# A change to a kernel

A Trainium2 kernel in Tile. Each change is traced through the code before it is run; then its result is given, and at the end why.

## The inputs

From the reference program:

~~~python
D_MODEL = 1024
BATCH = 1
SEQ = 512
DEPTH = 2
GRID_W = 64
CTX_LEN = 256
N_BRANCH = 3
N_MOD = 6
ATTN_HEADS = D_MODEL // 256
ATTN_HD = 64
ATTN_VD = 2 * ATTN_HD
ATTN_W = ATTN_HEADS * ATTN_VD
QBLOCK = 128
ROPE_BASE = 10000.0
ROPE_AXIS_DIM = ATTN_HD // 2
ROPE_FREQS = ROPE_AXIS_DIM // 2
LAMBDA_INIT_BASE = 0.8
LAMBDA_INIT_AMP = 0.6
LAMBDA_INIT_RATE = 0.3
POOL_WINDOWS = (2, 4, 8, 16)
POOL_GROUPS = len(POOL_WINDOWS)
POOL_W = D_MODEL // 2
POOL_GC = POOL_W // POOL_GROUPS
HYENA_W = D_MODEL // 2
HYENA_ORDER = 2
HYENA_SHORT = 3
HYENA_BANDS = 16
HYENA_EMB = 2 * HYENA_BANDS + 1
HYENA_FFN = 64
HYENA_FAST_DECAY = 0.3
HYENA_SLOW_DECAY = 1.5
HYENA_TARGET = 1e-2
FFN_HIDDEN = -(-(8 * D_MODEL) // (3 * 256)) * 256
Q0 = 0
K0 = Q0 + ATTN_W
V0 = K0 + ATTN_W
P0 = V0 + ATTN_W
H0 = P0 + POOL_W
G0 = H0 + (HYENA_ORDER + 1) * HYENA_W
IN_W = G0 + N_BRANCH * D_MODEL
EPS = 1e-6
kernel_name = 'hybrid_diffattn_pool_hyena_dit'
~~~

The reference program's inputs, by name, type and shape:

~~~text
x: float32 [1, 512, 1024]
c: float32 [1, 1024]
ctx: float32 [1, 256, 1024]
c_ctx: float32 [1024]
w_mod: float32 [2, 1024, 6144]
b_mod: float32 [2, 6144]
norm1_g: float32 [2, 1024]
norm2_g: float32 [2, 1024]
w_in: float32 [2, 1024, 6656]
lam_qk: float32 [2, 4, 64]
subln_g: float32 [2, 128]
w_attn_o: float32 [2, 512, 1024]
w_pool: float32 [2, 4, 128, 128]
pool_scale: float32 [2, 512]
w_pool_o: float32 [2, 512, 1024]
w_short: float32 [2, 3, 1536]
b_short: float32 [2, 1536]
hf_w1: float32 [2, 33, 64]
hf_b1: float32 [2, 64]
hf_freq1: float32 [2, 64]
hf_w2: float32 [2, 64, 64]
hf_b2: float32 [2, 64]
hf_freq2: float32 [2, 64]
hf_w3: float32 [2, 64, 2048]
hy_bias: float32 [2, 2, 512]
w_hy_o: float32 [2, 512, 1024]
w_out: float32 [2, 1024, 1024]
w_ffn_in: float32 [2, 1024, 5632]
w_ffn_out: float32 [2, 2816, 1024]
final_g: float32 [1024]
~~~

## The kernel

This version passes the check below. Parts that the changes do not touch are left out, as marked.

~~~python
import math
from contextlib import ExitStack
import numpy as np
import concourse.bass as bass
import concourse.tile as tile
from concourse import mybir
from concourse._compat import with_exitstack
F32 = mybir.dt.float32
F32R = mybir.dt.float32r
AF = mybir.ActivationFunctionType
ALU = mybir.AluOpType
AX = mybir.AxisListType
P = 128
D = 1024
L = 512
C = 256
T = L + C
KD = 8
FH = 22
HEADS = 4
EPS = 1e-6
WIN = (2, 4, 8, 16)
PADC = 8
MAGIC = 12582912.0
INV2PI = 0.15915494309189535
PI_LO = 3.1415925
# ... lines 27 to 30 left out
NCOL = 121
FFN_PARTS = ((6, 6, 5, 5), (8, 7, 7))
GF = (((1, 1, 0), (0, 1, 1)) * 3 + ((1, 1, 1), (1, 2, 2)), ((2, 1, 2), (2, 1, 2), (2, 1, 2), (2, 2, 2)))
GF0 = (2, 0)
def constants():
# ... lines 36 to 49 left out
    rope = np.zeros((P, 2, L), f)
# ... lines 51 to 53 left out
        rope[p, 0] = np.cos(a)
        rope[p, 1] = np.sin(a) * (-1.0 if (q % 32) < 16 else 1.0)
# ... lines 56 to 61 left out
    bands = np.linspace(1e-4, 15, 16, dtype=np.float64).astype(f)
    q0 = 0
    for n, base in ((L, 0), (C, L)):
        t01 = np.linspace(0.0, 1.0, n, dtype=np.float64).astype(f)
        tr = np.arange(n, dtype=f)
        an = (f(2.0 * math.pi) * tr)[:, None] * bands[None, :] / f(n)
        zz = np.concatenate([t01[:, None], np.cos(an), np.sin(an)], -1).astype(f)
        ex = np.exp(-t01[:, None] * deltas[None, :]).astype(f)
        nb = n // P
        z[:, 0, base:base + n] = zz.T
# ... lines 72 to 74 left out
        for m in range(-nb, nb):
            if m >= 0:
                v = ex[128 * m:128 * (m + 1)]
            else:
                t = 128 * (-m) - np.arange(P)
                v = np.where((t < n)[:, None], ex[np.minimum(t, n - 1)], 0.0)
            i = m + nb
            dec[q0 + i // 2, :, i % 2, :] = v
        q0 += nb
    c["zt"] = z
    c["dec"] = np.ascontiguousarray(dec.reshape(6, P, 2, 4, P).transpose(0, 3, 1, 2, 4))
# ... lines 86 to 108 left out
    def tiles(w, n):
        k, m = w.shape[1] // P, w.shape[2] // n
        return np.ascontiguousarray(w.reshape(-1, k, P, m, n).transpose(0, 3, 2, 1, 4)).reshape(-1, m, P, k * n)
# ... lines 112 to 122 left out
def build(ctx: ExitStack, tc: tile.TileContext, io: dict, out: bass.AP, dbg=None):
    nc = tc.nc
    V, A, PE, SP, G = nc.vector, nc.scalar, nc.tensor, nc.sync, nc.gpsimd
    cst = ctx.enter_context(tc.tile_pool(name="cst", bufs=1))
    sm = ctx.enter_context(tc.tile_pool(name="sm", bufs=4))
    wp = ctx.enter_context(tc.tile_pool(name="wp", bufs=2))
    keep = ctx.enter_context(tc.tile_pool(name="keep", bufs=1))
    dr = ctx.enter_context(tc.tile_pool(name="dr", bufs=1, space=bass.MemoryType.DRAM))
    uid = [0]
    def nm(s):
        uid[0] += 1
        return f"{s}{uid[0]}"
    ph = {}
    def phase(name, **tags):
        st = ExitStack()
        ph["pool"] = st.enter_context(tc.tile_pool(name=name, bufs=1, reuse_waits="tile"))
        ph["tags"] = tags
        return st
    def PT(tag, n, shape, dt=F32):
        size, cnt = ph["tags"][tag]
        assert int(np.prod(shape[1:])) * 4 <= size, (tag, n, shape)
        return ph["pool"].tile(shape, dt, tag=tag, name=nm(n), bufs=cnt)
    def TA(n, dt=F32R, shape=None):
        return keep.tile(shape or [P, T], dt, tag="a", name=nm(n), bufs=16)
    def TH(n, dt=F32):
        return keep.tile([P, T], dt, tag="h", name=nm(n), bufs=8)
    def TP(n, dt=F32, shape=None):
        return PT("p", n, shape or [P, min(ph["tags"]["p"][0] // 4, T)], dt)
    def TB(n, dt=F32, shape=None):
        return PT("b", n, shape or [P, 512], dt)
    def FB(tag, n, dt=F32, shape=None):
        return PT(tag if tag in ph["tags"] else "b", n, shape or [P, 512], dt)
    def SM(n, w, bufs=4):
        return sm.tile([P, w], F32, tag=f"sm{w}x{bufs}", name=nm(n), bufs=bufs)
    def CT(n, shape, dt=F32):
        return cst.tile(shape, dt, tag=n, name=n)
    ps = {}
    def open_psum(layer):
        st = ExitStack()
        ps["pool"] = st.enter_context(tc.tile_pool(name=f"ps{layer}", bufs=4, space=bass.MemoryType.PSUM))
        ps["layer"] = layer
        return st
    def PX(n="x"):
        return ps["pool"].tile([P, 512], F32, tag="x", name=nm(n), bufs=4)
    LAT, CTX = (0, L), (L, C)
    HALF = ((0, 256), (256, 256))
    class Acc:
        def __init__(self, rng):
            self.rng = rng
            if ps["layer"] == 0:
                t = ps["pool"].tile([P, 1024], F32, tag="d", name=nm("d"), bufs=2)
                self.aps = [t[:, c:c + n] for c, n in rng]
                end = rng[-1][0] + rng[-1][1]
                self.whole = [(t[:, rng[0][0]:end], rng[0][0], end - rng[0][0])]
            else:
                t = ps["pool"].tile([P, 512], F32, tag="d", name=nm("d"), bufs=4)
                self.aps = [t[:, c:c + n] if c < L else PX("dx")[:, 0:n] for c, n in rng]
                self.whole = [(a, c, n) for a, (c, n) in zip(self.aps, rng)]
        def segs(self):
            return [(a, c, n) for a, (c, n) in zip(self.aps, self.rng)]
        def pieces(self):
            return self.whole
    def split_to(hi, lo, src):
        A.copy(hi, src)
        V.tensor_tensor(out=lo, in0=src, in1=hi.bitcast(F32), op=ALU.subtract)
    ahead = [0]
    def units(src, K, mts, xs, rng, evict):
        per = 2 if K <= 4 else 1
        def step(m):
            n = K * per * P
            raw = wp.tile([P, 1024], F32, tag="wr", name=nm("wr"), bufs=3)
            SP.dma_start(out=raw[:, 0:n], in_=src(m))
            wh = wp.tile([P, 1024], F32R, tag="wh", name=nm("wh"), bufs=2)
            wl = wp.tile([P, 1024], F32R, tag="wl", name=nm("wl"), bufs=2)
# ... lines 197 to 199 left out
            for j in range(per):
                acc = Acc(rng)
                for k in range(K):
                    for pi, (w, xi) in enumerate(((wh, 0), (wh, 1), (wl, 0))):
                        c0 = (k * per + j) * P
                        for o, c, nn in acc.segs():
                            PE.matmul(o, w[:, c0:c0 + P], x[k][xi][:, c:c + nn],
                                      start=(k == 0 and pi == 0), stop=(k == K - 1 and pi == 2))
                evict(m + j, acc)
        return [lambda m=m: step(m) for m in mts]
    def rstd(src, n, inv_n, name):
        t = SM(name + "t", n)
        V.tensor_scalar(out=t[:], in0=src, scalar1=inv_n, scalar2=EPS, op0=ALU.mult, op1=ALU.add)
        s = SM(name + "s", n)
        A.activation(s[:], t[:], AF.Sqrt)
        r = SM(name + "r", n)
        V.reciprocal(r[:], s[:])
        q = SM(name + "q", n)
        V.tensor_tensor(out=q[:], in0=r[:], in1=r[:], op=ALU.mult)
        V.tensor_tensor(out=q[:], in0=q[:], in1=t[:], op=ALU.mult)
        V.tensor_scalar(out=q[:], in0=q[:], scalar1=-0.5, scalar2=1.5, op0=ALU.mult, op1=ALU.add)
        r2 = SM(name + "z", n)
        V.tensor_tensor(out=r2[:], in0=r[:], in1=q[:], op=ALU.mult)
        return r2
    def spread(r, j0, n):
        dg = TB("dg")
        for j in range(n):
            V.tensor_scalar(out=dg[:, j * P:(j + 1) * P], in0=ident[:], scalar1=r[:, j0 + j:j0 + j + 1],
                            scalar2=None, op0=ALU.mult)
        o = PX("sp")
        PE.matmul(o[:, 0:n * P], ones[:], dg[:, 0:n * P], start=True, stop=True)
        return o[:, 0:n * P]
    def sumsq_add(st, hk, c0, n):
        cs = slice(c0, c0 + n)
        if c0 not in st:
            st[c0] = keep.tile([P, L], F32, tag="ssq", name=nm("ssq"), bufs=2)
            A.activation(st[c0][:, 0:n], hk[:, cs], AF.Square)
        else:
            sq = TB("sq")
            A.activation(sq[:, 0:n], hk[:, cs], AF.Square)
            V.tensor_tensor(out=st[c0][:, 0:n], in0=st[c0][:, 0:n], in1=sq[:, 0:n], op=ALU.add)
    def stats(src, n):
        o = PX("st")
        for j in range(n):
            PE.matmul(o[:, j:j + 1], src[:, j * P:(j + 1) * P], ones[:, 0:1], start=True, stop=True)
        return o[:, 0:n]
    def norm_range(hs, st, rng, g, sh, a):
        c0, n = rng
        s = 0 if c0 < L else 1
        r = rstd(stats(st[c0], n // P), n // P, 1.0 / D, "n")
        b = spread(r, 0, n // P)
        cs = slice(c0, c0 + n)
        for k in range(KD):
            if len(a) <= k:
                a.append((TA("ah"), TA("al")))
            hi, lo = a[k]
            t = TB("nt")
            V.scalar_tensor_tensor(out=t[:, 0:n], in0=hs[k][:, cs], scalar=g[s][:, k:k + 1], in1=b,
                                   op0=ALU.mult, op1=ALU.mult)
            A.activation(hi[:, cs], t[:, 0:n], AF.Identity, bias=sh[s][:, k:k + 1])
            V.scalar_tensor_tensor(out=lo[:, cs], in0=t[:, 0:n], scalar=sh[s][:, k:k + 1],
                                   in1=hi[:, cs].bitcast(F32), op0=ALU.add, op1=ALU.subtract)
    cols = [CT(f"cols{l}", [P, NCOL]) for l in range(2)]
    mods = [CT(f"mod{l}", [P, 48, 2]) for l in range(2)]
    cact = CT("cact", [P, 8, 2])
    def first_norm(hs, more):
        o = PX("mo")
        ov = o[:, 0:16].rearrange("p (m v) -> p m v", v=2)
        acc = [[TB("ma") for _ in range(2)] for _ in range(2)]
        big = PT("kl", "xt", [P, 3, 1024])
        xt = [big[:, i] for i in range(3)] + [PT("u", "xt", [P, 1024])[:] for _ in range(2)]
        xt.append(PT("kc", "xt", [P, 1024])[:])
        ss = SM("ss", 24)
        sr = SM("sr", 6)
        for i in range(8):
            if i == 2:
                for j in range(6):
                    src = io["x"][0, j * P:(j + 1) * P] if j < 4 else io["ctx"][0, (j - 4) * P:(j - 3) * P]
                    SP.dma_start(out=xt[j], in_=src)
            hv = [TA("wm", F32, [P, 512]) for _ in range(2)]
            for h in range(2):
                SP.dma_start(out=hv[h][:], in_=io["w_mod_first"][0, 8 + i, :, h * 512:(h + 1) * 512])
            src = io["w_mod"][0][i * P:(i + 1) * P, 0:1024]
            if i < 7:
                t = PT("y", "wm", [P, 1024]) if i < 4 else wp.tile([P, 1024], F32, tag="wr", name=nm("wr"), bufs=3)
                SP.dma_start(out=t[:], in_=src)
                rows = [t[:, 0:512], t[:, 512:1024]]
            else:
                rows = [PT("mh", "wm", [P, 512])[:] for _ in range(2)]
                for h in range(2):
                    SP.dma_start(out=rows[h], in_=src[:, h * 512:(h + 1) * 512])
            for k in range(8):
                PE.matmul(ov[:, i, :], hv[k // 4][:, (k % 4) * P:(k % 4 + 1) * P], cact[:, k, :],
                          start=(k == 0), stop=(k == 7))
            for v in range(2):
                for h in range(2):
                    if i == 0:
                        V.tensor_scalar(out=acc[v][h][:], in0=rows[h], scalar1=cact[:, i, v:v + 1], scalar2=None,
                                        op0=ALU.mult)
                    else:
                        V.scalar_tensor_tensor(out=acc[v][h][:], in0=rows[h], scalar=cact[:, i, v:v + 1],
                                               in1=acc[v][h][:], op0=ALU.mult, op1=ALU.add)
            if i == 2:
                for j in range(6):
                    sq = ps["pool"].tile([P, 1024], F32, tag="d", name=nm("d"), bufs=2)
                    for q in range(4):
                        qs = slice(q * 256, q * 256 + 256)
                        A.activation(sq[:, qs], xt[j][:, qs], AF.Square, accum_out=ss[:, j * 4 + q:j * 4 + q + 1])
            if i == 2:
                V.tensor_reduce(out=sr[:], in_=ss[:].rearrange("p (j q) -> p j q", q=4), axis=AX.X, op=ALU.add)
                r = rstd(sr[:], 6, 1.0 / D, "n")
                for j in range(6):
                    V.tensor_scalar(out=xt[j], in0=xt[j], scalar1=r[:, j:j + 1], scalar2=None, op0=ALU.mult)
                for k in range(8):
                    tp = Acc([LAT, CTX])
                    for j in range(6):
                        ap, c0, _ = tp.segs()[j // 4]
                        PE.transpose(ap[:, j * P - c0:(j + 1) * P - c0], xt[j][:, k * P:(k + 1) * P], ident[:])
                    for ap, c0, n in tp.pieces():
                        A.copy(hs[k][:, c0:c0 + n], ap)
        for v in range(2):
            for m in range(8):
                PE.matmul(o[:, 16 + v * 8 + m:17 + v * 8 + m], acc[v][m // 4][:, (m % 4) * P:(m % 4 + 1) * P],
                          ones[:, 0:1], start=True, stop=True)
        for v in range(2):
            V.tensor_tensor(out=mods[0][:, 8:16, v], in0=ov[:, :, v], in1=cols[0][:, R_BM + 8:R_BM + 16],
# ... lines 326 to 330 left out
        for k in range(8):
            hi, lo = TA("ah"), TA("al")
            for s, (c0, n) in enumerate((LAT, CTX)):
# ... lines 334 to 337 left out
                V.tensor_tensor(out=lo[:, cs], in0=hs[k][:, cs], in1=hi[:, cs].bitcast(F32), op=ALU.subtract)
            a.append((hi, lo))
        return a
    def mod_steps(l, n, nv):
        for hf in range(2):
            acc = [FB("fl", "ma") for _ in range(nv)]
            for k in range(8):
# ... lines 345 to 347 left out
                for v in range(nv):
                    sc = cact[:, k, v:v + 1]
                    if k == 0:
                        V.tensor_scalar(out=acc[v][:], in0=raw[:], scalar1=sc, scalar2=None, op0=ALU.mult)
                    else:
                        V.scalar_tensor_tensor(out=acc[v][:], in0=raw[:], scalar=sc, in1=acc[v][:],
                                               op0=ALU.mult, op1=ALU.add)
                if k < 7:
                    yield False, nv
            o = PX("mo")
            for v in range(nv):
                for m in range(4):
                    PE.matmul(o[:, v * 4 + m:v * 4 + m + 1], acc[v][:, m * P:(m + 1) * P], ones[:, 0:1],
                              start=True, stop=True)
            m0 = n * 8 + hf * 4
            for v in range(nv):
                V.tensor_tensor(out=mods[l][:, m0:m0 + 4, v], in0=o[:, v * 4:v * 4 + 4],
                                in1=cols[l][:, R_BM + m0:R_BM + m0 + 4], op=ALU.add)
            yield True, nv
    background = []
    whole = [True]
    def step():
        while background:
            try:
                whole[0], cost = next(background[0])
                return cost
            except StopIteration:
                background.pop(0)
        return None
    def pump(n=1):
        while n > 0:
            c = step()
            if c is None:
                return
            n -= c
    def settle():
        while not whole[0]:
            step()
    def finish(n=0):
        while len(background) > n and step() is not None:
            pass
    def norm_cols(l, which, nv):
        sc = 1 if which == 0 else 4
        r = R_N1 if which == 0 else R_N2
        g, sh = [], []
        for v in range(nv):
            t = CT(nm(f"g{l}{which}{v}"), [P, 8])
            V.scalar_tensor_tensor(out=t[:], in0=mods[l][:, sc * 8:sc * 8 + 8, v], scalar=1.0,
                                   in1=cols[l][:, r:r + 8], op0=ALU.add, op1=ALU.mult)
            s = CT(nm(f"s{l}{which}{v}"), [P, 8])
            V.tensor_copy(s[:], mods[l][:, (sc - 1) * 8:sc * 8, v])
            g.append(t)
            sh.append(s)
        return g, sh
    HY0 = dict(fm=(3072, 4), mh=(3072, 2), b=(2048, 10), y=(4096, 4), w=(4096, 1), u=(6144, 2),
               kl=(14336, 1), kc=(6144, 1))
    HY1 = dict(fm=(2048, 4), b=(2048, 13), y=(4096, 4), u=(6144, 2), kl=(14336, 2))
    psum = open_psum(0)
    pst = phase("hyena0", **HY0)
    SP.dma_start(out=cact[:], in_=io["cc"])
    SP.dma_start(out=cols[0][:], in_=io["cols"][0])
    ident = CT("ident", [P, P])
    SP.dma_start(out=ident[:], in_=io["ident"])
    ones = CT("ones", [P, P])
    V.memset(ones[:], 1.0)
    A.activation(cact[:], cact[:], AF.Silu)
    dfth, dftl, idfth, idftl = (CT(n, [P, 2, P], F32R) for n in ("dfth", "dftl", "idfth", "idftl"))
    idft = CT("idft", [P, 2, P])
    sgn = CT("sgn", [P, 2])
    def transforms():
        dft = TB("dftraw")
        SP.dma_start(out=dft[:, 0:256], in_=io["dft"].rearrange("p r f -> p (r f)"))
        SP.dma_start(out=idft[:], in_=io["idft"])
        SP.dma_start(out=sgn[:], in_=io["sgn"])
        split_to(dfth[:].rearrange("p r f -> p (r f)"), dftl[:].rearrange("p r f -> p (r f)"), dft[:, 0:256])
        split_to(idfth[:], idftl[:], idft[:])
    def sin_of(dst, src, b, f):
        w = src.shape[1]
        x, t = FB("fx", "sx")[:, 0:w], FB("fx", "sn")[:, 0:w]
        V.tensor_scalar(out=x, in0=src, scalar1=b, scalar2=f, op0=ALU.add, op1=ALU.mult)
        V.tensor_scalar(out=t, in0=x, scalar1=INV2PI, scalar2=MAGIC, op0=ALU.mult, op1=ALU.add)
        V.tensor_scalar(out=t, in0=t, scalar1=-MAGIC, scalar2=None, op0=ALU.add)
        for cc in (C1, C2, C3):
            V.scalar_tensor_tensor(out=x, in0=t, scalar=-cc, in1=x, op0=ALU.mult, op1=ALU.add)
        V.tensor_scalar(out=x, in0=x, scalar1=PI_LO, scalar2=-PI_LO, op0=ALU.min, op1=ALU.max)
        A.activation(dst, x, AF.Sin)
    def mlp_steps(l, res):
        W = T if l == 0 else L
        rng = [LAT, CTX] if l == 0 else [LAT]
        z = [FB("fx", "z", F32, [P, W]) if l else PT("fm", "z", [P, W]) for _ in range(2)]
        for d in range(2):
            SP.dma_start(out=z[d][0:33, 0:W], in_=io["zt"][:, d, 0:W])
# ... lines 440 to 442 left out
        SP.dma_start(out=w12[64:128, 1, :], in_=io["hf_w2"][l])
        w3 = PT("w", "w3", [P, 2, 512])
        cl = cols[l]
        yield False, 0
        h = z
        for i in range(2):
            acc = [(PX("ml")[:, 0:n], c0, n) for c0, n in rng]
            for d in range(2):
                rs = slice(64 * d, 64 * d + 64)
                ks = rs if i else slice(0, 33)
                for o, c0, nn in acc:
                    PE.matmul(o[rs, :], w12[ks, i, :], h[d][ks, c0:c0 + nn], start=True, stop=True)
            hn = FB("fx", "fh", F32, [P, W]) if l else PT("fm", "fh", [P, W])
            for o, c0, nn in acc:
                sin_of(hn[:, c0:c0 + nn], o, cl[:, R_HF + 2 * i:R_HF + 1 + 2 * i],
                       cl[:, R_HF + 1 + 2 * i:R_HF + 2 + 2 * i])
            h = [hn, hn]
            if i == 0:
                for d in range(2):
                    SP.dma_start(out=w3[64 * d:64 * d + 64].rearrange("p o c -> p (o c)"),
                                 in_=io["hf_w3"][l][:, d * 1024:(d + 1) * 1024])
            yield False, 5
        hh, hl = PT("mh", "fhh", [P, W], F32R), PT("mh", "fhl", [P, W], F32R)
        res.append((hh, hl, w3))
        split_to(hh[:, 0:W], hl[:, 0:W], h[0][:, 0:W])
        yield False, 1
    def w3_cols(mlp, cg):
        w = FB("fl", "w3s", F32R, [P, 2, 2, P])
        src = mlp[2][:, :, cg * P:(cg + 1) * P]
        A.copy(w[:, 0], src)
        V.tensor_tensor(out=w[:, 1], in0=src, in1=w[:, 0].bitcast(F32), op=ALU.subtract)
        return w
    def filter_steps(l, mlp, cg, lat, rinv, seg_out):
        hh, hl, _ = mlp
        w3 = w3_cols(mlp, cg)
        nb = 4 if lat else 2
        base = 0 if lat else L
        q0 = 0 if lat else 4
        cc = slice(cg * P, cg * P + P)
        acc = FB("fl", "fa", shape=[P, 2, 2, P])
        af = acc[:].rearrange("p b o c -> p (b o c)")
        pairs = [-4, -2, 2, 0] if lat else [-2, 0]
        G = {}
        def seg(dl, cur, cb, pr, pb):
            K, done = seg_out(dl + nb - 1)
            for r in range(2):
                V.scalar_tensor_tensor(
                    out=K[:, :, r, :],
                    in0=cur[1 - r][:, cb * 256:cb * 256 + 256].rearrange("p (o c) -> p o c", o=2),
                    scalar=sgn[:, r:r + 1],
                    in1=pr[r][:, pb * 256:pb * 256 + 256].rearrange("p (o c) -> p o c", o=2),
                    op0=ALU.mult, op1=ALU.add)
            done()
# ... lines 496 to 553 left out
    def spectra(l, mlp, cg, lat):
        rinv = SM("rinv", 2, bufs=8)
        K = PT("kl" if lat else "kc", "K", [P, 7 if lat else 3, 2, 2, P])
        for _ in filter_steps(l, mlp, cg, lat, rinv[:], lambda i: (K[:, i], lambda: None)):
            pass
        return K, rinv
    rinv1 = CT("rinv1", [P, 4, 2])
    ksp = dr.tile([4, P, 7, 512], F32, name="ksp")
    def spectra_steps():
        res = []
        yield from mlp_steps(1, res)
        def place(cg, i):
            t = FB("fx", "K", F32, [P, 2, 2, P])
            return t, lambda: SP.dma_start(out=ksp[cg, :, i, :], in_=t[:].rearrange("p o r c -> p (o r c)"))
        for cg in range(4):
            yield from filter_steps(1, res[0], cg, True, rinv1[:, cg, :], lambda i, cg=cg: place(cg, i))
        yield True, 0
    def forward(vh, vl, nb):
        u = PT("u", "U", [P, 3, nb, P])
        w = nb * P
        for r in range(2):
            o = PX("ur")
            PE.matmul(o[:, 0:w], dfth[:, r, :], vh[:, 0:w], start=True, stop=False)
            PE.matmul(o[:, 0:w], dfth[:, r, :], vl[:, 0:w], start=False, stop=False)
            PE.matmul(o[:, 0:w], dftl[:, r, :], vh[:, 0:w], start=False, stop=True)
            A.copy(u[:, 1 + r].rearrange("p b c -> p (b c)"), o[:, 0:w])
            if r == 1:
                A.activation(u[:, 0].rearrange("p b c -> p (b c)"), o[:, 0:w], AF.Copy, scale=-1.0)
        return u
# ... lines 583 to 597 left out
    class Conv:
        def __init__(self, l, mlp, cg, lat):
            self.l, self.mlp, self.cg, self.lat = l, mlp, cg, lat
            self.nb = 4 if lat else 2
            self.w = self.nb * P
            self.base = 0 if lat else L
            self.ready = False
        def filt(self):
            if not self.ready:
                if self.l:
                    self.K, self.rinv = PT("kl", "K", [P, 7, 2, 2, P]), rinv1[:, self.cg, :]
                    SP.dma_start(out=self.K[:].rearrange("p i o r c -> p (i o r c)"),
                                 in_=ksp[self.cg].rearrange("p i f -> p (i f)"))
                else:
                    self.K, self.rinv = spectra(self.l, self.mlp[0], self.cg, self.lat)
                self.ready = True
        def start(self, v, x1, x2):
# ... lines 615 to 627 left out
            self.U = forward(vh, vl, nb)
        def first(self):
            self.y = spectral(self.K, 0, self.U, self.nb)
        def middle(self):
# ... lines 632 to 641 left out
            V.tensor_tensor(out=z[:, 0:w], in0=o[:, 0:w], in1=self.xt[:, 0:w], op=ALU.mult)
            zh, zl = TB("zh", F32R), TB("zl", F32R)
            split_to(zh[:, 0:w], zl[:, 0:w], z[:, 0:w])
            self.U = forward(zh, zl, nb)
        def second(self):
            nb, w = self.nb, self.w
            ds = slice(self.base, self.base + w)
            y = spectral(self.K, 1, self.U, nb)
            o = PX("yo")
            for i in range(nb):
                for r in range(2):
                    PE.matmul(o[:, i * P:(i + 1) * P], y[:, i, r, :], idft[:, r, :], start=(r == 0), stop=(r == 1))
            V.scalar_tensor_tensor(out=self.x2[:, ds], in0=o[:, 0:w], scalar=self.rinv[:, 1:2],
                                   in1=self.x2[:, ds], op0=ALU.mult, op1=ALU.mult)
    swap = list(range(16, 32)) + list(range(0, 16))
    def layer(l, a, hs, pst, prepare):
        last = l == 1
        cx = not last
        W = T if cx else L
        cl = cols[l]
        rng = [LAT, CTX] if cx else [LAT]
        cuts = [LAT, CTX] if cx else list(HALF)
        streams = [False, True] if cx else [True]
        win = lambda m: io["w_in"][l, m]
        mlp = []
        convs = [Conv(l, mlp, cg, lat) for cg in range(4) for lat in streams]
        if l:
            hsp = dr.tile([KD, P, T], F32, name=f"hsp{l}")
# ... lines 670 to 673 left out
        ysp = dr.tile([4, P, T], F32, name=f"ysp{l}")
        gsp = dr.tile([24, P, T], F32, name=f"gsp{l}")
        def gate(mt, acc):
            g = TP("gt") if "p" in ph["tags"] else TH("gt")
            for o, c0, nn in acc.pieces():
                A.activation(g[:, c0:c0 + nn], o, AF.Sigmoid)
            SP.dma_start(out=gsp[mt - 28, :, 0:W], in_=g[:, 0:W])
        gates = units(win, 8, range(28, 52), a, rng, gate)
        def fill(n):
            for _ in range(n):
                if gates:
                    gates.pop(0)()
        fm = {}
        def short(mt, acc):
            j = mt - 16
            y = TH("x2") if j >= 8 else PT("fm", "fm", [P, W])
            for o, c0, nn in acc.pieces():
                A.activation(y[:, c0:c0 + nn], o, AF.Identity, scale=cl[:, R_WS + 12 + j:R_WS + 13 + j],
                             bias=cl[:, R_BS + j:R_BS + j + 1])
            for tap, (a0, b0) in ((0, (1, 0)), (24, (0, 1))):
                for o, c0, nn in acc.segs():
                    V.scalar_tensor_tensor(out=y[:, c0 + a0:c0 + nn - b0], in0=o[:, b0:nn - a0],
                                           scalar=cl[:, R_WS + tap + j:R_WS + tap + j + 1],
                                           in1=y[:, c0 + a0:c0 + nn - b0], op0=ALU.mult, op1=ALU.add)
            fm[j] = y
        def hin(cg):
            for u in units(win, 8, [16 + cg, 20 + cg, 24 + cg], a, rng, short):
                u()
        hin(0)
        ahead[0] = 3000
        prepare(mlp)
        convs[0].filt()
        fill(GF0[l])
        convs[0].start(fm[0], fm[4], fm[8])
        for i, u in enumerate(convs):
            nxt = convs[i + 1] if i + 1 < len(convs) else None
            u.first()
            fill(GF[l][i][0])
            u.middle()
            if nxt:
                nxt.filt()
                if nxt.cg != u.cg:
                    hin(nxt.cg)
                nxt.start(fm[nxt.cg], fm[4 + nxt.cg], fm[8 + nxt.cg])
            fill(GF[l][i][1])
            u.second()
            if nxt is None or nxt.cg != u.cg:
                SP.dma_start(out=ysp[u.cg, :, 0:W], in_=u.x2[:, 0:W])
            fill(GF[l][i][2])
        pst.close()
        pst = phase(f"att{l}", qz=(4 * W, 4), kv=(4 * T, 8), aw=(4 * T, 4), pp=(4 * (W + 24), 5), at=(2048, 6),
                    b=(2048, 6 if cx else 11), rope=(2048, 2), pw=(512, 3))
        rope = [PT("rope", "rope", [P, L]) for _ in range(2)]
        for i in range(2):
            SP.dma_start(out=rope[i][:], in_=io["rope"][:, i, :])
        qkv = [{} for _ in range(HEADS)]
        qz = [[PT("qz", "qz", [P, W], F32R) for _ in range(2)] for _ in range(2)]
        for m in range(2):
            for t in qz[m]:
                G.memset(t[64 - 64 * m:128 - 64 * m, :].bitcast(F32), 0.0)
        def roped(mt, acc):
            segs = acc.segs()
            o = segs[0][0]
            sw, t1 = TB("sw"), TB("rt")
            V.stream_shuffle(out=sw[:], in_=o, mask=swap)
            V.tensor_tensor(out=sw[:], in0=sw[:], in1=rope[1][:], op=ALU.mult)
            V.tensor_tensor(out=t1[:], in0=o, in1=rope[0][:], op=ALU.mult)
            V.tensor_tensor(out=t1[:], in0=t1[:], in1=sw[:], op=ALU.add)
            src = [(t1, 0, L)] + ([(segs[1][0], L, C)] if len(segs) > 1 else [])
            if mt < 4:
                for t, c0, n in src:
                    for m in range(2):
                        rs = slice(64 * m, 64 * m + 64)
                        split_to(qz[m][0][rs, c0:c0 + n], qz[m][1][rs, c0:c0 + n], t[rs, 0:n])
            else:
                hi, lo = PT("kv", "kh", [P, T], F32R), PT("kv", "kl", [P, T], F32R)
                for t, c0, n in src:
                    split_to(hi[:, c0:c0 + n], lo[:, c0:c0 + n], t[:, 0:n])
                qkv[mt % 4]["k"] = (hi, lo)
        def vtok(mt, acc):
            hi, lo = PT("kv", "vth", [P, T], F32R), PT("kv", "vtl", [P, T], F32R)
            for v, c0, n in acc.segs():
                vf = TB("vf")
                A.copy(vf[:, 0:n], v)
                o = PX("vtp")
                for j in range(n // P):
                    PE.transpose(o[:, j * P:(j + 1) * P], vf[:, j * P:(j + 1) * P], ident[:])
                split_to(hi[:, c0:c0 + n], lo[:, c0:c0 + n], o[:, 0:n])
            qkv[mt % 4]["v"] = (hi, lo)
        def qkv_units(h):
            return (units(win, 8, [8 + h], a, [LAT, CTX], vtok) + units(win, 8, [4 + h], a, [LAT, CTX], roped)
                    + units(win, 8, [h], a, rng, roped))
        def weights(h, q0, lat):
            kh, kl = qkv[h]["k"]
            qs = slice(q0, q0 + P)
            sl = [PX("s"), PX("s")] if lat else None
            sct = PX("sc")
            scs = [sct[:, m * 256:m * 256 + 256] for m in range(2)]
            for m in range(2):
                qh, ql = qz[m]
                for pi, (x, y) in enumerate(((qh, kh), (qh, kl), (ql, kh))):
                    kw = dict(start=(pi == 0), stop=(pi == 2))
                    if lat:
                        PE.matmul(sl[m][:], x[:, qs], y[:, 0:L], **kw)
                    PE.matmul(scs[m], x[:, qs], y[:, L:T], **kw)
            mx = SM("mx", 8, bufs=6)
            V.tensor_reduce(out=mx[:, 0:2], in_=sct[:].rearrange("p (m k) -> p m k", m=2), axis=AX.X, op=ALU.max)
            if lat:
                for m in range(2):
                    V.tensor_reduce(out=mx[:, 2 + m:3 + m], in_=sl[m][:], axis=AX.X, op=ALU.max)
                V.tensor_tensor(out=mx[:, 0:2], in0=mx[:, 0:2], in1=mx[:, 2:4], op=ALU.max)
            V.tensor_scalar(out=mx[:, 4:6], in0=mx[:, 0:2], scalar1=-0.125, scalar2=None, op0=ALU.mult)
            su = SM("su", 8, bufs=6)
            ec = TB("ec")
            el = []
            for m in range(2):
                A.activation(ec[:, m * 256:m * 256 + 256], scs[m], AF.Exp, scale=0.125, bias=mx[:, 4 + m:5 + m],
                             accum_out=su[:, m:m + 1])
                if lat:
                    e = TB("el")
                    A.activation(e[:], sl[m][:], AF.Exp, scale=0.125, bias=mx[:, 4 + m:5 + m],
                                 accum_out=su[:, 2 + m:3 + m])
                    el.append(e)
            if lat:
                V.tensor_tensor(out=su[:, 0:2], in0=su[:, 0:2], in1=su[:, 2:4], op=ALU.add)
            V.reciprocal(su[:, 4:6], su[:, 0:2])
            V.tensor_tensor(out=su[:, 6:7], in0=su[:, 5:6], in1=nlam[:, l:l + 1], op=ALU.mult)
            aw = PT("aw", "aw", [P, T])
            for e0, e1, c0, nn in (([(el[0][:], el[1][:], 0, L)] if lat else [])
                                   + [(ec[:, 0:256], ec[:, 256:512], L, C)]):
                A.activation(aw[:, c0:c0 + nn], e0, AF.Copy, scale=su[:, 4:5])
                V.scalar_tensor_tensor(out=aw[:, c0:c0 + nn], in0=e1, scalar=su[:, 6:7],
                                       in1=aw[:, c0:c0 + nn], op0=ALU.mult, op1=ALU.add)
            return aw
        def values(h, aws, q0, ot):
            lat = q0 < L
            vh, vl = qkv[h]["v"]
            kts = list(range(6)) if lat else [4, 5]
            ats = []
            for kt in kts[::2]:
                o = PX("at")
                for j in range(2):
                    for i in range(2):
                        c = (j * 2 + i) * P
                        PE.transpose(o[:, c:c + P], aws[i][:, (kt + j) * P:(kt + j + 1) * P], ident[:])
                ah, al = PT("at", "ath", [P, 512], F32R), PT("at", "atl", [P, 512], F32R)
                split_to(ah[:], al[:], o[:])
                ats += [(ah, al, 0), (ah, al, 256)]
            o = PX("av")
            n = 0
            for kt, (ah, al, c) in zip(kts, ats):
                ks = slice(kt * P, (kt + 1) * P)
                for x, y in ((vh, ah), (vh, al), (vl, ah)):
                    PE.matmul(o[:, 0:256], x[:, ks], y[:, c:c + 256], start=(n == 0), stop=(n == 3 * len(kts) - 1))
                    n += 1
            A.copy(ot[:, q0:q0 + 256], o[:, 0:256])
        def sub_stats(ot):
            o = PX("st")
            for c0, n in rng:
                sq = TB("osq")
                A.activation(sq[:, 0:n], ot[:, c0:c0 + n], AF.Square)
                for j in range(n // P):
                    PE.matmul(o[:, c0 // P + j:c0 // P + j + 1], sq[:, j * P:(j + 1) * P], ones[:, 0:1],
                              start=True, stop=True)
            return rstd(o[:, 0:W // P], W // P, 1.0 / P, "o")
        def sub_norm(ot, r):
            for c0, n in rng:
                b = spread(r, c0 // P, n // P)
                cs = slice(c0, c0 + n)
                V.scalar_tensor_tensor(out=ot[:, cs], in0=ot[:, cs], scalar=subg[:, l:l + 1], in1=b,
                                       op0=ALU.mult, op1=ALU.mult)
        LP = PADC + L + PADC
        PB = LP + C + PADC
        mixed = []
        def pool(mt, acc):
            g = mt - 12
            u, n1, n2 = (PT("pp", "pu", [P, PB if cx else LP]) for _ in range(3))
            for c0, n in ((0, PADC), (PADC + L, PADC)) + (((LP + C, PADC),) if cx else ()):
                V.memset(u[:, c0:c0 + n], 0.0)
            places = [(PADC, 0, L)] + ([(LP, L, C)] if cx else [])
            for (o, c0, nn), (pc, _, _) in zip(acc.segs(), places):
                A.copy(u[:, pc:pc + nn], o)
            cur, lo, hi = u, 0, LP + C + PADC if cx else LP
            s = 1
            while s < WIN[g]:
                nx = n2 if cur is n1 else n1
                h0 = s // 2 if s > 1 else 1
# ... lines 861 to 868 left out
            for pc, c0, nn in places:
# ... lines 870 to 872 left out
                V.scalar_tensor_tensor(out=pt[:, c0:c0 + nn], in0=cur[:, pc:pc + nn], scalar=1.0 / WIN[g],
                                       in1=u[:, pc:pc + nn], op0=ALU.mult, op1=ALU.subtract)
            p_h, p_l = PT("pp", "ph", [P, W], F32R), PT("pp", "pq", [P, W], F32R)
            split_to(p_h[:, 0:W], p_l[:, 0:W], pt[:, 0:W])
            wt = PT("pw", "wpr", [P, P])
            SP.dma_start(out=wt[:], in_=io["w_pool"][l, g])
            wh, wl = PT("pw", "wph", [P, P], F32R), PT("pw", "wpl", [P, P], F32R)
            split_to(wh[:], wl[:], wt[:])
            ac = Acc(rng)
            for o, c0, nn in ac.segs():
                for pi, (x, y) in enumerate(((wh, p_h), (wh, p_l), (wl, p_h))):
                    PE.matmul(o, x[:], y[:, c0:c0 + nn], start=(pi == 0), stop=(pi == 2))
            mx = TH("mx")
            for o, c0, nn in ac.pieces():
                A.activation(mx[:, c0:c0 + nn], o, AF.Copy, scale=cl[:, R_PS + g:R_PS + g + 1])
            mixed.append(mx)
        oraw = []
        for u in qkv_units(0):
            u()
        left = []
        for h in range(HEADS):
            dense = units(win, 8, [12 + h], a, rng, pool)
            dense += qkv_units(h + 1) if h + 1 < HEADS else gates
            def fill(n=1):
                for _ in range(n):
                    if dense:
                        dense.pop(0)()
            def rest(n):
                while left and left[0][0] <= n:
                    left.pop(0)[1]()
            ot = TH("ot")
            oraw.append(ot)
            aws = [weights(h, i * P, True) for i in range(2)]
            fill()
            rest(0)
            aws += [weights(h, i * P, True) for i in range(2, 4)]
            fill()
            values(h, aws[0:2], 0, ot)
            rest(1)
            if cx:
                awc = [weights(h, L + i * P, False) for i in range(2)]
            fill(2)
            values(h, aws[2:4], 256, ot)
            rest(2)
            r = {}
            if cx:
                left.append((0, lambda h=h, awc=awc, ot=ot: values(h, awc, L, ot)))
            left.append((0, lambda ot=ot, r=r: r.update(r=sub_stats(ot))))
            left.append((1, lambda ot=ot, r=r: sub_norm(ot, r["r"])))
        fill(9)
        rest(9)
        settle()
        pst.close()
        pw = T if cx else L
        pst = phase(f"mrg{l}", p=(4 * pw, 26 if cx else 38), b=(2048, 6))
        def split_all(ts):
            res = []
            for t in ts:
                hi, lo = TP("sh", F32R), TP("sl", F32R)
                split_to(hi[:, 0:W], lo[:, 0:W], t[:, 0:W])
                res.append((hi, lo))
            return res
        mg = {}
        if cx:
            for n in (2, 3, 4):
                background.append(mod_steps(0, n, 2))
        def gated(i, acc):
            g = TP("gl")
            SP.dma_start(out=g[:, 0:W], in_=gsp[i, :, 0:W])
            for o, c0, nn in acc.pieces():
                V.tensor_tensor(out=g[:, c0:c0 + nn], in0=o, in1=g[:, c0:c0 + nn], op=ALU.mult)
            return g
        def ev_p(d, acc):
            mg[d] = gated(8 + d, acc)
        def ev_a(d, acc):
            g = gated(d, acc)
            V.tensor_tensor(out=mg[d][:, 0:W], in0=mg[d][:, 0:W], in1=g[:, 0:W], op=ALU.add)
        ms = {}
        def ev_y(d, acc):
            g = gated(16 + d, acc)
            V.tensor_tensor(out=g[:, 0:W], in0=mg[d][:, 0:W], in1=g[:, 0:W], op=ALU.add)
            hi, lo = TA("gh"), TA("gl2")
            split_to(hi[:, 0:W], lo[:, 0:W], g[:, 0:W])
            ms[d] = (hi, lo)
        def branch(name, ts, ev):
            xs = split_all(ts)
            for u in units(lambda m: io[name][l, m // 2], 4, range(0, 8, 2), xs, rng, ev):
                u()
                pump(2)
# ... lines 962 to 964 left out
        for j in range(4):
            t = TH("yl")
            SP.dma_start(out=t[:, 0:W], in_=ysp[j, :, 0:W])
            yl.append(t)
        branch("w_hy_o", yl, ev_y)
        if cx:
            finish(2)
            settle()
        pst.close()
        pst = (phase("ffn0", p=(4 * T, 15), b=(2048, 4), mh=(2048, 2), w=(4096, 1), fl=(2048, 3), fg=(2048, 6),
                     fx=(2048, 7)) if cx else phase("ffn1", p=(2048, 32), b=(2048, 12)))
        h2 = {}
        st2 = {}
        def ev_out(d, acc):
            for o, c0, nn in acc.segs():
                if d not in h2:
                    h2[d] = TH("h")
                    SP.dma_start(out=h2[d][:, 0:W], in_=hsp[d, :, 0:W])
                cs = slice(c0, c0 + nn)
                s = 0 if c0 < L else 1
                V.scalar_tensor_tensor(out=h2[d][:, cs], in0=o, scalar=mods[l][:, 16 + d, s:s + 1],
                                       in1=h2[d][:, cs], op0=ALU.mult, op1=ALU.add)
                sumsq_add(st2, h2[d], c0, nn)
        a = []
        nxt = []
        for r in cuts:
            for u in units(lambda m: io["w_out"][l, m], 8, range(8), [ms[d] for d in range(8)], [r], ev_out):
                u()
                pump(4)
# ... lines 994 to 997 left out
        hs = [h2[d] for d in range(8)]
        if cx:
            background.append(mod_steps(0, 5, 2))
            for n in range(6):
                background.append(mod_steps(1, n, 2 if n < 2 else 1))
            background.append(spectra_steps())
        f0 = 0
        st3 = {}
        sg, hid = {}, {}
        def ev_gate(f, acc):
            if f not in sg:
                sg[f] = TP("si")
            for o, c0, nn in acc.pieces():
                A.activation(sg[f][:, c0:c0 + nn], o, AF.Silu)
        def ev_up(mt, acc):
            f = mt - FH
            if f not in hid:
                hid[f] = (TP("hh", F32R), TP("hl", F32R))
            hi, lo = hid[f]
            for o, c0, nn in acc.pieces():
                cs = slice(c0, c0 + nn)
                V.tensor_tensor(out=sg[f][:, cs], in0=o, in1=sg[f][:, cs], op=ALU.mult)
                split_to(hi[:, cs], lo[:, cs], sg[f][:, cs])
        def ffn_in(f, r, n=3):
            wsrc = lambda m: io["w_ffn_in"][l, m]
            for u in units(wsrc, 8, [f], a, r, ev_gate) + units(wsrc, 8, [FH + f], a, r, ev_up):
                u()
                pump(n)
# ... lines 1026 to 1035 left out
            def ev_h(d, acc):
                for o, c0, nn in acc.segs():
                    cs = slice(c0, c0 + nn)
                    s = 0 if c0 < L else 1
                    V.scalar_tensor_tensor(out=hs[d][:, cs], in0=o, scalar=mods[l][:, 40 + d, s:s + 1],
                                           in1=hs[d][:, cs], op0=ALU.mult, op1=ALU.add)
                    if final:
                        sumsq_add(st3, hs[d], c0, nn)
# ... lines 1044 to 1056 left out
    gb = []
    def finish_out(hs, st, r):
        c0, n = r
        if not gb:
# ... lines 1061 to 1079 left out
    def first_filters(mlp):
        for _ in mlp0:
            pass
        mlp.extend(res)
# ... lines 1084 to 1109 left out
    hs, st, a1 = layer(0, a0, hs, pst, first_filters)
    psum.close()
    psum = open_psum(1)
    pst = phase("hyena1", **HY1)
# ... lines 1114 to 1117 left out
_OUT = (1, L, D)
def kernel(**inputs):
# ... lines 1120 to 1125 left out
    for n, a in data.items():
        arrays[f"in_{n}_dram"] = a
        io[n] = nc.dram_tensor(f"in_{n}_dram", a.shape, mybir.dt.from_np(a.dtype), kind="ExternalInput").ap()
    out = nc.dram_tensor("out_0_dram", _OUT, F32, kind="ExternalOutput").ap()
# ... lines 1130 to 1134 left out
~~~

## The check

Each version is built for the chip and then run in the instruction-level simulator with its race detector on. The run must end, and the outputs must be finite and agree with the reference within bounds. A version can fail by a data race, a semaphore race, a deadlock, NaN or inf, wrong values, a read of memory that it has not written, or a refusal by the build. The simulator fills memory that was never written with NaN and refuses most reads of bytes that still belong to an earlier tile. Tile gives a tile its slot at its first write; tiles of one tag take their slots in the order in which the code first writes them, while other ready work may be reordered; a deadlock over slots is found when the kernel is built.

## Change 1, to the kernel above

~~~diff
--- before.py
+++ after.py
@@ -137,6 +137,8 @@
         st = ExitStack()
         ph["pool"] = st.enter_context(tc.tile_pool(name=name, bufs=1, reuse_waits="tile"))
         ph["tags"] = tags
+        for t, (size, cnt) in tags.items():
+            ph["pool"].tile([P, size // 4], F32, tag=t, name=nm("first"), bufs=cnt)
         return st
     def PT(tag, n, shape, dt=F32):
         size, cnt = ph["tags"][tag]
@@ -272,7 +274,7 @@
         ss = SM("ss", 24)
         sr = SM("sr", 6)
         for i in range(8):
-            if i == 2:
+            if i == 0:
                 for j in range(6):
                     src = io["x"][0, j * P:(j + 1) * P] if j < 4 else io["ctx"][0, (j - 4) * P:(j - 3) * P]
                     SP.dma_start(out=xt[j], in_=src)
@@ -299,13 +301,13 @@
                     else:
                         V.scalar_tensor_tensor(out=acc[v][h][:], in0=rows[h], scalar=cact[:, i, v:v + 1],
                                                in1=acc[v][h][:], op0=ALU.mult, op1=ALU.add)
-            if i == 2:
+            if i == 0:
                 for j in range(6):
                     sq = ps["pool"].tile([P, 1024], F32, tag="d", name=nm("d"), bufs=2)
                     for q in range(4):
                         qs = slice(q * 256, q * 256 + 256)
                         A.activation(sq[:, qs], xt[j][:, qs], AF.Square, accum_out=ss[:, j * 4 + q:j * 4 + q + 1])
-            if i == 2:
+            if i == 0:
                 V.tensor_reduce(out=sr[:], in_=ss[:].rearrange("p (j q) -> p j q", q=4), axis=AX.X, op=ALU.add)
                 r = rstd(sr[:], 6, 1.0 / D, "n")
                 for j in range(6):
@@ -399,9 +401,9 @@
             g.append(t)
             sh.append(s)
         return g, sh
-    HY0 = dict(fm=(3072, 4), mh=(3072, 2), b=(2048, 10), y=(4096, 4), w=(4096, 1), u=(6144, 2),
-               kl=(14336, 1), kc=(6144, 1))
-    HY1 = dict(fm=(2048, 4), b=(2048, 13), y=(4096, 4), u=(6144, 2), kl=(14336, 2))
+    HY0 = dict(kc=(6144, 1), mh=(3072, 2), w=(4096, 1), fm=(3072, 4), kl=(14336, 1), u=(6144, 2), b=(2048, 10),
+               y=(4096, 4))
+    HY1 = dict(fm=(2048, 4), kl=(14336, 2), u=(6144, 2), b=(2048, 13), y=(4096, 4))
     psum = open_psum(0)
     pst = phase("hyena0", **HY0)
     SP.dma_start(out=cact[:], in_=io["cc"])
@@ -721,8 +723,8 @@
                 SP.dma_start(out=ysp[u.cg, :, 0:W], in_=u.x2[:, 0:W])
             fill(GF[l][i][2])
         pst.close()
-        pst = phase(f"att{l}", qz=(4 * W, 4), kv=(4 * T, 8), aw=(4 * T, 4), pp=(4 * (W + 24), 5), at=(2048, 6),
-                    b=(2048, 6 if cx else 11), rope=(2048, 2), pw=(512, 3))
+        pst = phase(f"att{l}", rope=(2048, 2), bv=(2048, 3), kv=(4 * T, 8), qz=(4 * W, 4), pw=(512, 3),
+                    b=(2048, 3 if cx else 7), aw=(4 * T, 4), pp=(4 * (W + 24), 5), at=(2048, 6))
         rope = [PT("rope", "rope", [P, L]) for _ in range(2)]
         for i in range(2):
             SP.dma_start(out=rope[i][:], in_=io["rope"][:, i, :])
@@ -734,7 +736,7 @@
         def roped(mt, acc):
             segs = acc.segs()
             o = segs[0][0]
-            sw, t1 = TB("sw"), TB("rt")
+            sw, t1 = (PT("bv", "rt", [P, L]) for _ in range(2))
             V.stream_shuffle(out=sw[:], in_=o, mask=swap)
             V.tensor_tensor(out=sw[:], in0=sw[:], in1=rope[1][:], op=ALU.mult)
             V.tensor_tensor(out=t1[:], in0=o, in1=rope[0][:], op=ALU.mult)
@@ -753,7 +755,7 @@
         def vtok(mt, acc):
             hi, lo = PT("kv", "vth", [P, T], F32R), PT("kv", "vtl", [P, T], F32R)
             for v, c0, n in acc.segs():
-                vf = TB("vf")
+                vf = PT("bv", "vf", [P, L])
                 A.copy(vf[:, 0:n], v)
                 o = PX("vtp")
                 for j in range(n // P):
@@ -805,9 +807,7 @@
                 V.scalar_tensor_tensor(out=aw[:, c0:c0 + nn], in0=e1, scalar=su[:, 6:7],
                                        in1=aw[:, c0:c0 + nn], op0=ALU.mult, op1=ALU.add)
             return aw
-        def values(h, aws, q0, ot):
-            lat = q0 < L
-            vh, vl = qkv[h]["v"]
+        def turn(aws, lat):
             kts = list(range(6)) if lat else [4, 5]
             ats = []
             for kt in kts[::2]:
@@ -819,6 +819,10 @@
                 ah, al = PT("at", "ath", [P, 512], F32R), PT("at", "atl", [P, 512], F32R)
                 split_to(ah[:], al[:], o[:])
                 ats += [(ah, al, 0), (ah, al, 256)]
+            return ats
+        def values(h, ats, q0, ot):
+            kts = list(range(6)) if q0 < L else [4, 5]
+            vh, vl = qkv[h]["v"]
             o = PX("av")
             n = 0
             for kt, (ah, al, c) in zip(kts, ats):
@@ -828,10 +832,15 @@
                     n += 1
             A.copy(ot[:, q0:q0 + 256], o[:, 0:256])
         def sub_stats(ot):
+            sqs = []
+            for c0, n in rng:
+                sq = keep.tile([P, L], F32, tag="ssq", name=nm("osq"), bufs=2)
+                A.activation(sq[:, 0:n], ot[:, c0:c0 + n], AF.Square)
+                sqs.append((sq, c0, n))
+            return sqs
+        def sub_rstd(sqs):
             o = PX("st")
-            for c0, n in rng:
-                sq = TB("osq")
-                A.activation(sq[:, 0:n], ot[:, c0:c0 + n], AF.Square)
+            for sq, c0, n in sqs:
                 for j in range(n // P):
                     PE.matmul(o[:, c0 // P + j:c0 // P + j + 1], sq[:, j * P:(j + 1) * P], ones[:, 0:1],
                               start=True, stop=True)
@@ -897,30 +906,40 @@
                 for _ in range(n):
                     if dense:
                         dense.pop(0)()
-            def rest(n):
-                while left and left[0][0] <= n:
-                    left.pop(0)[1]()
+            def rest():
+                if left:
+                    left.pop(0)()
             ot = TH("ot")
             oraw.append(ot)
+            m = {}
             aws = [weights(h, i * P, True) for i in range(2)]
+            rest()
             fill()
-            rest(0)
+            rest()
             aws += [weights(h, i * P, True) for i in range(2, 4)]
+            m["a"] = turn(aws[0:2], True)
             fill()
-            values(h, aws[0:2], 0, ot)
-            rest(1)
-            if cx:
-                awc = [weights(h, L + i * P, False) for i in range(2)]
-            fill(2)
-            values(h, aws[2:4], 256, ot)
-            rest(2)
-            r = {}
-            if cx:
-                left.append((0, lambda h=h, awc=awc, ot=ot: values(h, awc, L, ot)))
-            left.append((0, lambda ot=ot, r=r: r.update(r=sub_stats(ot))))
-            left.append((1, lambda ot=ot, r=r: sub_norm(ot, r["r"])))
-        fill(9)
-        rest(9)
+            rest()
+            values(h, m["a"], 0, ot)
+            awc = [weights(h, L + i * P, False) for i in range(2)] if cx else None
+            fill()
+            m["b"] = turn(aws[2:4], True)
+            rest()
+            fill()
+            values(h, m["b"], 256, ot)
+            def tail_turn(m=m, awc=awc):
+                if awc:
+                    m["c"] = turn(awc, False)
+            def tail_values(h=h, m=m, ot=ot):
+                if "c" in m:
+                    values(h, m["c"], L, ot)
+                m["sq"] = sub_stats(ot)
+            def tail_rstd(m=m):
+                m["r"] = sub_rstd(m["sq"])
+            left += [tail_turn, tail_values, tail_rstd, lambda m=m, ot=ot: sub_norm(ot, m["r"])]
+        while left or dense:
+            rest()
+            fill()
         settle()
         pst.close()
         pw = T if cx else L
~~~

### Trace

1. The hunks in order.
 - `phase`: one unwritten tile per tag, shape `[P, size // 4]`, `bufs=cnt`.
 - `first_norm`: three `if i == 2` become `if i == 0`; touches `xt` (tags `kl`, `u`, `kc`), PSUM tag `d`, `ss`, `sr`, `hs`.
 - `HY0`, `HY1`: the same tags and sizes in another order.
 - `att{l}`: tags reordered; `b` of 6 or 11 becomes `bv` 3 plus `b` 3 or 7.
 - `roped`, `vtok`: scratch moves from `b` to `bv`.
 - `values` is split into `turn` (tag `at`) and `values`.
 - `sub_stats` is split; its squares move to `keep` tag `ssq`, 2 slots; `sub_rstd` is new.
 - The head loop: `rest` pops one item; four tail closures per head; a final `while left or dense`.

2. `ph["pool"].tile([P, size // 4], F32, tag=t, ...)` returns a tile that nobody writes. Does it eat a slot? A slot is given at the first write, so `kl` with one slot stays free for `big`. The call only fixes each tag's place and size. All sizes divide by 4, and F32 beside F32R in a tag has the same bytes. The passing `pool` also makes `u, n1, n2`, but part of that function is left out, so it does not show whether an unwritten tile is accepted.

3. Space. Declared sizes are now reserved in full. `pp` in layer 1 declares 4*(512+24) = 2144 bytes and its tiles need 528*4 = 2112, so five slots grow by 32 bytes each at most. `b` plus `bv` is 6 in layer 0 as before, 10 against 11 in layer 1, which saves 2048 bytes. `ssq` already has two 2048-byte slots. No growth that matters.

4. `first_norm` at i=0. Writes of `xt[j]`: six DMAs, three into `big`, two into `u`, one into `kc`; list indices 0 to 5 exist. Their reads, the squares and `V.tensor_scalar(out=xt[j]...)`, follow in the same trip. Is `ident` written before the transposes? `SP.dma_start(out=ident[:], in_=io["ident"])` stands before any call. Is `ss` complete before the reduce? The 24 columns j*4+q are all written for j 0..5, q 0..3, in the trip that reduces them.

5. PSUM in `first_norm`: `o` holds one `x` slot, at i=0 closed on column pair 0 with `stop=(k == 7)`. The `sq` and `tp` tiles use tag `d`, two slots of two banks, each dead after its activation or copies. The trips i=1..7 start new groups in `o`'s bank; the Trainium skill's PSUM page says a starting matmul clears the bits and not the data, so earlier finished columns survive. Nothing in later trips reads `xt`.

6. `bv`, three slots. `roped` holds `sw` and `t1`, both dead at its end. `vtok` holds one `vf` at a time. At most two are live in code order. `[P, L]` is 2048 bytes, which passes the assert of `PT`; `vf[:, 0:n]` has n at most 512.

7. `b`, three slots in layer 0. `weights` with `lat` writes `ec`, `el`, `el`: three live, then the `aw` lines read them all. The next `weights` takes a slot of `b` once a tile that holds one has had its reads. `spread` takes one `dg`, read by one matmul. Could a fourth be needed at once? `osq`, `vf`, `sw`, `rt` have left the tag, and no printed call inside `weights` takes another, so three suffice. Hidden lines of `pool` are not guessed at.

8. `aw`, four slots, head 1 of layer 0. Previous `awc` 2 live, new `aws[0:2]` makes 4. First `rest()` runs `tail_turn`, the last reader of that `awc`. The next `weights` pair makes 4 again. `m["a"] = turn(aws[0:2], True)` frees two, then `awc` makes 4, `turn(aws[2:4])` frees two. The head ends with 2. The limit is met and never passed.

9. `at`, six slots. `turn` with kts 0..5 makes three pairs, six tiles. Sequence: `tail_turn` 2 tiles, `tail_values` ends them at the second `rest()`, `turn` a 6, `values` a frees 6, `turn` b 6, `values` b frees 6. The next `tail_turn` comes after that. In code order no tile waits for a later reader. `awc` columns 512..767 are the ones written by `(ec[:, 0:256], ec[:, 256:512], L, C)`, and `turn(awc, False)` reads kt 4 and 5, the same columns.

10. `left` accounting. Four closures per head, four `rest()` per head, so each head begins with exactly four. Defaults `m=m, awc=awc, ot=ot, h=h` bind the values of that head. In layer 1 `awc` is None, `tail_turn` does nothing and `"c" in m` is false. After head 3 the `while` runs four trips: turn, values, rstd, norm. `ot` is then normalised before the merge phase reads `oraw`.

11. Operands replaced under readers: `qz` is one fixed set, rewritten by the q unit. `dense` for h<3 is pool, v, k, q; the four `fill()` calls take one each. The q unit is the fourth, after `awc = [weights(...)]`, so all reads of head h's q precede the rewrite. Tag `kv`, eight slots: v of h-1 is last read by `tail_values` at the second `rest()`, while v of h+1 is first written at the second `fill()`, later. Live peak in code order: k,v of h (4) plus v of h+1 (2) = 6, within the eight slots.

12. `ssq`, two slots: layer 0 takes LAT and CTX per head, freed by `sub_rstd`, before the next head's pair. `st2` comes later; layer 0's `st3` is not consumed in printed lines before layer 1, but the normed operand `a1` must exist before layer 1's first units, so its statistics are read earlier. `sub_rstd` gives `r2` in `sm6x4`, held until `sub_norm`; no other width-6 tile is written between.

13. Tag `h`, eight slots, head 3. Gates left in layer 0: 24 - 2 - 20 = 2. First write order: `mx3`, `gt`, `ot3`, `gt`. With `ot` 4 and `mx` 4 live the last `gt` is a ninth. Does it hang? The old loop had the same order: one gate before `ot3`, the rest after. `split_all` copies of `mixed` into `p` do not read that `gt`, so they may run ahead and free a slot; the row involved, `gsp[23]`, is wanted last. Layer 1 has 24 - 21 = 3 gates: one before `ot3`, two after, again as before; four `d` slots leave two free. The new tails use `ssq`, `b`, `at` and `x`, none of them waiting on `gt`, so attention drains and the merge can start.

14. PSUM `x`, four slots: `weights` 3 live, `turn`, `values`, `sub_rstd` and `spread` one each, all read before the next call ends. Tag reordering in the phases changes only which bytes are shared across phases, and Tile waits there per earlier tile; all hyena readers precede attention in code.

15. Weighing: the riskiest access is the held `at` and `aw` tiles across `turn` and `values`, closed by the second `rest()` standing before `m["a"] = turn(...)`. The remaining doubt is the builder's handling of never-written tiles and the ninth `h` tile of step 13. No fault is established; the forecast is a pass.

Verdict before the run: it passes the check (chance of passing: 83 in 100).

### Result

The version passed the check.

## Why change 1 passed

A near version deadlocked:

~~~text
DeadlockException: Deadlock detected!
Tile el1011_5343 (needed by I-5344, InstActivation from kernel.py::796) is waiting for a slot of tag 'b' of pool 'att0' (bufs=3); all of that tag's slots are held by ec1010_5341, osq1003_5315, osq1004_5317.
Tile s1015_5357 (needed by I-5365, InstMatmult from kernel.py::779) is waiting for a slot of tag 'x' of pool 'ps0' (bufs=4); all of that tag's slots are held by s1005_5319, s1006_5320, s1014_5356, sc1016_5358.
Tile wph1240_6565 (needed by I-6567, InstTensorCopy from kernel.py::188) is waiting for a slot of tag 'pw' of pool 'att0' (bufs=3); all of that tag's slots are held by wph1119_5929, wpl1120_5930, wpr1239_6563.
[cut]
~~~

From that version to this one:

~~~diff
--- before.py
+++ after.py
@@ -835,5 +835,5 @@
             sqs = []
             for c0, n in rng:
-                sq = TB("osq")
+                sq = keep.tile([P, L], F32, tag="ssq", name=nm("osq"), bufs=2)
                 A.activation(sq[:, 0:n], ot[:, c0:c0 + n], AF.Square)
                 sqs.append((sq, c0, n))
~~~

One place where the change can break is the squares that `sub_stats` now leaves alive. `tail_values` writes them at the second `rest()`. Their readers, the matmuls in `sub_rstd`, are issued only at the third. Between the two stands `aws += [weights(h, i * P, True) for i in range(2, 4)]`, and each call needs `ec`, `el` and `el` together: all three slots of `b` in `att0`.

The near version kept the squares there with `sq = TB("osq")`. Its message shows `b` held by `ec1010_5341`, `osq1003_5315` and `osq1004_5317`, with `el1011_5343` waiting. Likely the rest follows from that: until that exponential and the one after it run, `s1005_5319` and `s1006_5320`, already read by `V.tensor_reduce`, still have a reader to come, `s1014_5356` and `sc1016_5358` fill tag `x`, and the matmul I-5365 waits for `s1015_5357`. The matmuls that would free the squares come later in the code and write `o = PX("st")`, a tile of tag `x` first written after `s1015_5357`, so they cannot run ahead. The `pw` wait is likely a consequence too.

This version writes `sq = keep.tile([P, L], F32, tag="ssq", name=nm("osq"), bufs=2)`. The two slots hold one head's LAT and CTX squares, and `b` keeps three for `weights`. The rule comes from the code and the message: a tile held across another user of its tag counts against that tag's slots. Tile finds this while building, so no program reaches a chip.

The trace in hindsight. The forecast was right. Step 7 decided it with step 12: three `b` slots suffice because `osq` has left the tag, and `ssq` holds one head's pair until `sub_rstd`. Step 15 ranks `at` and `aw` as the riskiest and leaves out the squares; the near run shows that the squares deadlock when they stay in `b`.

Step 10 is false in "each head begins with exactly four": head 0 begins with none, since `left = []`, so its four `rest()` calls do nothing; heads 1 to 3 begin with four.

Step 2 rested on a guess about never-written tiles, with part of `pool` left out; step 13 on a guess that the merge copies can run ahead of the last `gt`. The build settles that neither stops it. Step 12 on `st3` used left-out lines, and its `sm6x4` holds for layer 0 only: in layer 1 `W // P` is 4. Nothing here tests the chip.

To carry over. When a change splits a helper so that a scratch tile is written in one deferred step and read in a later one, count that tile against its tag's slots together with every user of the tag between the two steps.
